# A change to a kernel

A Trainium2 kernel in raw Bass. Each change is traced through the code before it is run; then its result is given, and at the end why.

## The inputs

From the reference program:

~~~python
D_MODEL = 1024
BATCH = 1
SEQ = 256
DEPTH = 2
D_MIX = D_MODEL
MLA_HEADS = 8
NOPE_DIM = 64
ROPE_DIM = 32
V_DIM = 64
QK_DIM = NOPE_DIM + ROPE_DIM
Q_RANK = 256
KV_RANK = 128
MLA_WIDTH = MLA_HEADS * V_DIM
LRU_WIDTH = D_MIX - MLA_WIDTH
LRU_BLOCKS = 8
LRU_BLOCK = LRU_WIDTH // LRU_BLOCKS
CONV_WIDTH = 4
LRU_C = 8.0
IN_SPLITS = (Q_RANK, Q_RANK + KV_RANK, Q_RANK + KV_RANK + ROPE_DIM,
             Q_RANK + KV_RANK + ROPE_DIM + LRU_WIDTH)
IN_COLS = Q_RANK + KV_RANK + ROPE_DIM + 2 * LRU_WIDTH
D_FF = 2816
N_EXPERTS = 8
TOP_K = 2
D_FF_EXPERT = 3584
N_DENSE = (DEPTH + 1) // 2
N_MOE = DEPTH // 2
ROPE_THETA = 10000.0
Q_BLOCK = 128
EPS = 1e-6
kernel_name = "hymba_mla_rglru_moe_adaln_trunk"
~~~

The reference program's inputs, by name, type and shape:

~~~text
x: float32 [1, 256, 1024]
c: float32 [1, 1024]
positions: int32 [1, 256]
w_ada: float32 [2, 2, 1024, 3072]
b_ada: float32 [2, 2, 3072]
norm_gain: float32 [2, 2, 1024]
w_in: float32 [2, 1024, 1440]
latent_gain: float32 [2, 384]
w_q_up: float32 [2, 256, 768]
w_kv_up: float32 [2, 128, 1024]
q_gain: float32 [2, 96]
k_gain: float32 [2, 96]
conv_w: float32 [2, 4, 512]
conv_b: float32 [2, 512]
w_a: float32 [2, 8, 64, 64]
b_a: float32 [2, 512]
w_x: float32 [2, 8, 64, 64]
b_x: float32 [2, 512]
lru_lambda: float32 [2, 512]
out_gain: float32 [2, 1024]
w_out: float32 [2, 1024, 1024]
ffn_w_gate: float32 [1, 1024, 2816]
ffn_w_up: float32 [1, 1024, 2816]
ffn_w_down: float32 [1, 2816, 1024]
router_w: float32 [1, 1024, 8]
moe_w_gate: float32 [1, 8, 1024, 3584]
moe_w_up: float32 [1, 8, 1024, 3584]
moe_w_down: float32 [1, 8, 3584, 1024]
~~~

## The kernel

This version passes the check below. Parts that the changes do not touch are left out, as marked.

~~~python
from contextlib import ExitStack
import numpy as np
import concourse.bass as bass
from concourse import mybir
from concourse.alu_op_type import AluOpType as ALU
F32 = mybir.dt.float32
F32R = mybir.dt.float32r
I32 = mybir.dt.int32
U32 = mybir.dt.uint32
ACT = mybir.ActivationFunctionType
AX = mybir.AxisListType.X
P = 128
# ... lines 13 to 15 left out
GELU_B = float(np.sqrt(2.0 / np.pi))
# ... lines 17 to 21 left out
def cody_waite():
    c1 = 6.28125
    c2 = float(np.round((TWO_PI - c1) * 2.0 ** 21) / 2.0 ** 21)
    return c1, c2, float(np.float32(TWO_PI - c1 - c2))
def trunk(nc, x_in, c_in, pos_in, w_ada, b_ada, norm_gain, w_in, latent_gain, w_q_up, w_kv_up, q_gain, k_gain,
          conv_w, conv_b, w_a, b_a, w_x, b_x, lru_lambda, out_gain, w_out, ffn_gate, ffn_up, ffn_down,
          router_w, moe_gate, moe_up, moe_down, out):
    _, SEQ, D = x_in.shape
# ... lines 30 to 43 left out
    NE = router_w.shape[2]
    D_FFE = moe_gate.shape[3]
    LAT = Q_RANK + KV_RANK + ROPE
    NT = SEQ // P
    KD = D // P
# ... lines 49 to 53 left out
    SCALE = float(QK) ** -0.5
    assert NT == 2 and KD == 8 and LT == 4 and H == 8 and V == 64 and D_FF % FW == 0 and D_FFE % EW == 0
    assert DEPTH == 2 and Q_RANK == 256 and KV_RANK == 128
    inv_freq = [float(np.float32(1e4) ** np.float32(-2 * i / ROPE)) for i in range(HALF)]
    with ExitStack() as ctx:
        def sb(name, cols, dt=F32):
            return ctx.enter_context(nc.sbuf_tensor(name, [P, cols], dt))
        def two_views(name, cols):
            with nc.sbuf_tensor(f"{name}_r", [P, cols], F32R) as rounded:
                pass
            return sb(name, cols), rounded
        sems = {}
        def sem(name):
            if name not in sems:
                sems[name] = ctx.enter_context(nc.semaphore(name))
            return sems[name]
        ps = ctx.enter_context(nc.psum_tensor("ps", [P, 8, 512], F32))
        PIECE = KD * EW
        HALFP = PIECE // 2
        arena = sb("arena", SLOTS * PIECE)
        CELL = 3 * D
# ... lines 75 to 77 left out
        x = sb("x", NT * D)[:, :].rearrange("p (t d) -> p t d", t=NT)
        hT, hTr = (v[:, :].rearrange("p (k n) -> p k n", k=KD) for v in two_views("hT", KD * SEQ))
        F, Fr = two_views("F", 3724)
        ident = sb("ident", P)
        identr = ctx.enter_context(nc.sbuf_tensor("identr", [P, P], F32R))
        gainc = sb("gainc", 6)
        nm2 = sb("nm2", 2 * LT)
        ones = sb("ones", P)
        zero = sb("zero", 2)
        iota = sb("iota", SEQ + 1)
        colA = sb("colA", 126)
        colB = sb("colB", 96)
        adav = sb("adav", 4 * 24)[:, :].rearrange("p (a n) -> p a n", a=4)
        adaA = sb("adaA", 4 * KD)[:, :].rearrange("p (a n) -> p a n", a=4)
        cact = sb("cact", KD)
        hb = sb("hb", 16)
        m2ls = sb("m2ls", 2 * LT)
        st = sb("st", 48)
        rs = sb("rs", 48)
        mx = sb("mx", 2 * H)
        den = sb("den", 2 * H)
        mark = sb("mark", 16)
        posm = sb("posm", NT * NE)[:, :].rearrange("p (t e) -> p t e", t=NT)
# ... lines 101 to 106 stand in the diff
        wl = splitr[:, SPLITS * HALFP:].rearrange("p (s n) -> p s n", s=SPLITS)
        tokens, tokensr = two_views("tokens", 3 * D)
        def part(buf, at, *dims):
            n = int(np.prod(dims))
            v = buf[:, at:at + n]
            if len(dims) == 1:
                return v
            names = "abcd"[:len(dims)]
            return v.rearrange(f"p ({' '.join(names)}) -> p {' '.join(names)}",
                               **{k: d for k, d in zip(names[1:], dims[1:])})
        xn = part(F, 0, NT, D)
        gr = part(F, 0, LT, SEQ)
        cT = part(F, 1024, 3, SEQ)
        xp = part(F, 1792, LT, SEQ + TAPS - 1)
        maskr = part(Fr, 2828, P)
        mask = part(F, 2956, P)
        gains = part(F, 3084, 4, ROPE)
        rt = part(F, 3212, 2, NT, 2, ROPE)
        cs = part(F, 3468, NT, 2, HALF)
        rw = part(F, 3532, KD, NE)
        tri = part(F, 3596, P)
# ... lines 128 to 141 left out
        osb = part(F, 1792, NT, H, V)
        yx = part(F, 1792, 2, 512)
# ... lines 144 to 154 left out
        f_tg = part(F, 0, FT * SEQ)
        f_hid = part(F, FT * SEQ, FT * SEQ)
        hh = part(tokensr, 0, KD, SEQ)
        hl = hTr
        fh = part(tokensr, KD * SEQ, 2, FT * SEQ)
        fl = part(Fr, 2 * FT * SEQ, 2, FT * SEQ)
        hTh = part(tokensr, 0, KD, P)
        hTl = part(tokensr, KD * P, KD, P)
        fTs = part(tokensr, 2 * KD * P, 2, EFT * P)
        hnat = part(F, 0, NT, D)
        e_tg = part(F, 2048, EW)
        e_hid = part(F, 2560, EW)
        fTs_last = part(Fr, 2048, 2, EFT * P)
# ... lines 168 to 175 stand in the diff
        rowbuf = part(work, 12800, 512)
        cpad = part(work, 17728, KD, 63)
        pick = part(work, 18232, 8)
        gacc = lq.rearrange("p i n -> p (i n)")
        ynat = hT[:, 0:KD // 2, :].rearrange("p k n -> p (k n)")
        moe_gate_acc = part(tokens, 2 * D, D)
        moe_gate_bias = tokens[0:1, 0:D]
        gate_row = hT[:, KD // 2:KD, :].rearrange("p k n -> p (k n)")
        pos_i = sb("pos_i", NT, I32)
        pos_f = sb("pos_f", NT)
# ... lines 186 to 190 left out
        def place(cell, cols):
            if cell < CELLS:
                return arena[:, cell * CELL:cell * CELL + cols]
            if cell < TOKENS:
                return split[:, (cell - SPLIT0) * CELL:(cell - SPLIT0) * CELL + cols]
            return tokens[:, 0:cols]
# ... lines 197 to 211 left out
        GATE = (((0, 1, 1, 2 * D), (1, 1, 2, 2 * D), (2, 1, TOKENS, 2 * D), (3, 3, 5, 0), (6, 2, 6, 0)),
# ... lines 213 to 258 left out
        for kind, a, i, cell, _ in fills:
# ... lines 260 to 262 left out
        for kind, a, i, cell, _ in late:
# ... lines 264 to 274 left out
        def ada_cols(a):
            return 2 * D if a < 2 else 3 * D
        ffn_gate_bias = place(0, CELL)[0:1, 2 * D:]
# ... lines 278 to 282 left out
        def gate_home(a):
            return place(0, CELL)[:, 2 * D:] if a == 0 else place(11, CELL)[:, 2 * D:]
# ... lines 285 to 302 left out
        def bank2(b, n=2):
            return ps[:, b:b + n, :].rearrange("p b n -> p (b n)")
# ... lines 305 to 314 left out
        def _(sp):
            sp.dma_start(x[:, :, :], x_in[0].rearrange("(t p) d -> p t d", p=P)).then_inc(sem("x_in"), 16)
            def piece(i, e):
                kind, c = pieces[i]
                at = piece_slot(i) * PIECE
                es = bass.ds(e, 1)
                if kind == "d":
                    src = moe_down[0, es, c * EW:(c + 1) * EW, :].rearrange("e (f p) n -> p (e f) n", p=P)
                    dst = part(arena, at, EFT, D)
# ... lines 324 to 328 left out
            for n, (kind, a, i, cell, waits) in enumerate(fills):
# ... lines 330 to 336 left out
                if kind == "ffn":
                    f = slice(i * FW, (i + 1) * FW)
                    for u, src, dims in (("g", ffn_gate[0][:, f].rearrange("(k p) f -> p k f", p=P), (KD, FW)),
                                         ("u", ffn_up[0][:, f].rearrange("(k p) f -> p k f", p=P), (KD, FW)),
                                         ("d", ffn_down[0][f, :].rearrange("(f p) n -> p f n", p=P), (FT, D))):
# ... lines 342 to 350 left out
                elif kind == "bias":
                    sp.dma_start(gate_home(a), b_ada[a // 2, a % 2, 2 * D:].unsqueeze(0).broadcast_to([P, D]))\
# ... lines 353 to 357 left out
                elif kind == "wout":
                    n = min(3, KD - 3 * i)
                    sp.dma_start(part(place(cell, n * D), 0, n, D),
                                 w_out[a, i * 3 * P:(i * 3 + n) * P, :].rearrange("(k p) n -> p k n", p=P))\
                        .then_inc(s, 16)
                else:
                    sp.dma_start(wq, w_q_up[a].rearrange("(k p) n -> p k n", p=P)).then_inc(s, 16)
                    sp.dma_start(wkv, w_kv_up[a]).then_inc(s, 16)
                    for g, w in enumerate((w_a, w_x)):
                        pair = w[a].rearrange("(i two) r c -> two r i c", two=2)
                        for two in range(2):
                            r = slice(64 * two, 64 * two + 64)
# ... lines 370 to 378 left out
            passes = sp.value_load(meta[0:1, COUNT:COUNT + 1], min_val=NE, max_val=2 * NE)
            AHEAD = (SPLITS + 1) // 2
            rest(1, sp.value_load(meta[0:1, 1:2], min_val=0, max_val=NE - 1), 0, AHEAD)
            with sp.Fori(1, passes) as p:
                e, e_next = (sp.value_load(meta[0:1, bass.ds(q, 1)], min_val=0, max_val=NE - 1) for q in (p, p + 1))
# ... lines 384 to 390 left out
        def _(pool):
# ... lines 392 to 410 left out
            for l in range(DEPTH):
# ... lines 412 to 418 left out
                g.memset(wbd[:, 0, :, :], 0.0).then_inc(sem("pad"), 1)
                g.memset(wbd[:, 1, :, :], 0.0).then_inc(sem("pad"), 1)
                g.memset(xp[:, :, 0:TAPS - 1], 0.0).then_inc(sem("pad"), 1)
                pool.wait_ge(sem("pad"), 3 * (l + 1))
                g.memset(mark[:, 0:1], 0.0).then_inc(sem("wbd_zero"), 1)
                if l == 0:
                    for kind, a, k, cell, waits in late:
                        for name, value in waits:
                            pool.wait_ge(sem(name), value)
                        if kind == "gate":
                            dst, src = gate_piece(a, k)
                            g.dma_start(dst, src).then_inc(sem("late_gate_in"), 16)
                            continue
                        if kind == "bias":
                            g.dma_start(ffn_gate_bias, b_ada[0, 1, 2 * D:].unsqueeze(0))\
                                .then_inc(sem("late_bias_in"), 16)
                            continue
                        g.dma_start(place(cell, 3 * D), w_ada[a // 2, a % 2, k * P:(k + 1) * P, :])\
                            .then_inc(late_sem(cell), 16)
            pool.wait_ge(sem("ada_red"), 4)
            g.dma_start(moe_gate_bias, b_ada[1, 1, 2 * D:].unsqueeze(0)).then_inc(sem("late_bias_in"), 16)
            pool.wait_ge(sem("hnat_ps"), 2)
            g.memset(swT, 0.0).then_inc(sem("no_outputs"), 1)
            g.memset(ynat, 0.0).then_inc(sem("no_outputs"), 1)
            g.iota(w_row[:, :, 1:2], pattern=[[P, NT], [1, 1]], base=0, channel_multiplier=1,
                   allow_small_or_imprecise_dtypes=True).then_inc(sem("no_outputs"), 1)
            pool.wait_ge(sem("no_outputs"), 3)
            g.memset(mark[:, 3:4], 0.0).then_inc(sem("y_sb"), 1)
            pool.wait_ge(sem("hnat"), 2)
            g.dma_start(h_rows.rearrange("(t p) d -> p t d", p=P), hnat).then_inc(sem("late_bias_in"), 16)
            pool.wait_ge(sem("meta"), 1)
# ... lines 450 to 459 stand in the diff
            tr = nc.tensor.transpose
            def ada_rows(k):
                w = place(wait_fill(pe, "ada", 0, k), 2 * D)
                for r in range(4):
                    last = mm(ps[32 * r:32 * r + 32, 7, :], cpad[:, k, 31 - r:63 - r], w[:, 512 * r:512 * r + 512],
                              start=k == 0, stop=k == KD - 1, skip_group_check=True)
                last.then_inc(sem("ada_row"), 1)
            def row_columns(rows, bank):
                for i in range(4):
                    last = mm(ps[:, bank, 8 * i:8 * i + 8], rows[:, i * P:(i + 1) * P], pick, start=True, stop=True)
                return last
            def ada_columns(acc, js, bank, last_step):
                pe.wait_ge(sem("ada_step"), last_step)
                for j in js:
                    last = mm(ps[:, bank, j:j + 96], acc[:, j * P:(j + 1) * P], ones[:, 0:96],
# ... lines 475 to 488 left out
            def gate_row_sums(acc, bank):
                for half in range(2):
                    last = mm(ps[:, bank + half, :], ones[:, :], acc[:, 512 * half:512 * half + 512], start=True, stop=True)
# ... lines 492 to 504 left out
            def mixer(l):
# ... lines 506 to 516 left out
                else:
                    tile_transposes(2, 0)
                    pe.wait_ge(sem("x_new"), 2 * NT)
                    gate_row_sums(place(0, CELL)[:, 2 * D:], 6)
# ... lines 521 to 526 left out
                def latents(t, k):
                    return mm(ps[:, 4 + t, 0:LAT], hT[:, k, t * P:(t + 1) * P], win(k, 0, LAT),
                              start=(k == 0), stop=(k == KD - 1), skip_group_check=True)
                def recurrent(which, k):
                    b0 = (6, 0)[which]
                    for i in range(LT):
                        c0 = LAT + which * LRU + i * P
                        last = mm(ps[:, b0 + i // 2, (i % 2) * SEQ:(i % 2 + 1) * SEQ], win(k, c0, c0 + P),
# ... lines 535 to 622 left out
                pe.wait_ge(sem("xr"), l + 1)
# ... lines 624 to 663 left out
                parts = [part(place(wait_fill(pe, "wout", l, i), 3 * D), 0, 3, D) for i in range(3)]
# ... lines 665 to 689 left out
            def dense():
                norm_transposes(1, lambda: ada_reduce(place(TOKENS, 3 * D), 2 * KD, 0, step["ada", 1, KD - 1]))
                def triple(out_, w, xh, xl, first, last_):
                    h, lo = (s[:, w[0], w[1]:w[1] + P] for s in (wh, wl))
                    mm(out_, h, xh, start=first, stop=False, skip_group_check=True)
                    mm(out_, h, xl, start=False, stop=False, skip_group_check=True)
                    return mm(out_, lo, xh, start=False, stop=last_, skip_group_check=True)
                def down_triple(out_, xh, xl, at, first, last_):
                    b, c0 = at
                    h, lo = wh[:, b, c0:c0 + 512], wl[:, b, c0:c0 + 512]
                    mm(out_, xh, h, start=first, stop=False, skip_group_check=True)
                    mm(out_, xh, lo, start=False, stop=False, skip_group_check=True)
                    return mm(out_, xl, h, start=False, stop=last_, skip_group_check=True)
                for n, (kind, c) in enumerate(units):
                    if n == len(units) - 1:
# ... lines 705 to 707 left out
                        ada_reduce(place(0, 3 * D), 2 * KD, 0, step["ada", 2, KD - 1])
                    pe.wait_ge(sem("f_lo"), n + 1)
                    if kind == "d":
                        pe.wait_ge(sem("fl"), c + 1)
                        for t in range(NT):
                            for half in range(2):
                                for f in range(FT):
                                    fs = slice(f * SEQ + t * P, f * SEQ + (t + 1) * P)
                                    last = down_triple(ps[:, 4 + 2 * t + half, :], fh[:, c % 2, fs], fl[:, c % 2, fs],
                                                       (n % SPLITS, f * D + half * 512), c == 0 and f == 0,
# ... lines 718 to 731 left out
            def experts():
                def logits(t):
                    for k in range(KD):
                        last = mm(ps[:, 2 + t, 0:NE], hT[:, k, t * P:(t + 1) * P], rw[:, k, :],
# ... lines 736 to 738 left out
                for i in range(SPLITS):
                    mm(ps[:, 0, 0:1], ident[:, :], zero[:, 0:1], start=True, stop=True).then_inc(sem("w_used"), 1)
# ... lines 741 to 752 left out
                    last.then_inc(sem("hnat_ps"), 1)
                pe.wait_ge(sem("chosen"), 1)
                both = rs[:, 0:NT * NE]
                first = rs[:, 0:NE].unsqueeze(1).broadcast_to([P, 2, NE])
                mm(ps[:, 2, 0:2 * NE], tri, both, start=True, stop=False, skip_group_check=True)
                mm(ps[:, 2, NE:3 * NE].rearrange("p (a e) -> p a e", a=2), ones[:, :], first, start=False, stop=False,
                   skip_group_check=True)
                mm(ps[:, 2, 2 * NE:3 * NE], ones[:, :], rs[:, NE:2 * NE], start=False, stop=True, skip_group_check=True)\
# ... lines 761 to 766 left out
                passes = pe.value_load(meta[0:1, COUNT:COUNT + 1], min_val=NE, max_val=2 * NE)
# ... lines 768 to 770 left out
            def gather(p):
                pe.wait_ge(sem("sel"), p + 1)
                for k in range(KD):
                    for t in range(NT):
                        last = mm(ps[:, 2 + k // 4, (k % 4) * P:(k % 4 + 1) * P], hnat[:, t, k * P:(k + 1) * P],
# ... lines 776 to 778 left out
            def slot_rows(p):
                pe.wait_ge(sem("sel"), p + 1)
                for t in range(NT):
                    last = mm(ps[:, 7, 0:1], sel[:, t, :], w_row[:, t, 1:2], start=(t == 0), stop=(t == NT - 1))
# ... lines 783 to 789 left out
            def weights(p):
                for t in range(NT):
                    tr(ps[:, 7, t * P:(t + 1) * P], sel[:, t, :], ident[:, :])
                for t in range(NT):
# ... lines 794 to 809 stand in the diff
                for t in range(NT):
                    for half in range(2):
                        mm(ps[:, 2 - 2 * t + half, :], swT[:, t * P:(t + 1) * P],
                           ynat[:, half * 512:(half + 1) * 512], start=True, stop=True)\
                            .then_inc(sem("last_ps"), 1)
            def one_pass(p):
                def triple(out_, xh, xl, at, n, first, last_):
                    b, c0 = at
                    h, lo = wh[:, b, c0:c0 + n], wl[:, b, c0:c0 + n]
                    mm(out_, xh, h, start=first, stop=False, skip_group_check=True)
                    mm(out_, xh, lo, start=False, stop=False, skip_group_check=True)
                    return mm(out_, xl, h, start=False, stop=last_, skip_group_check=True)
                for j in range(HP):
                    kind, c = pieces[j // 2]
# ... lines 824 to 834 stand in the diff
                        for f in range(EFT // 2):
                            ff = half * EFT // 2 + f
                            for n in range(2):
                                last = triple(ps[:, 4 + n, :], *(x_[:, ff * P:(ff + 1) * P] for x_ in fT_parts(c)),
                                              (j % SPLITS, f * D + n * 512), 512, c == 0 and ff == 0,
                                              c == ECHUNKS - 1 and ff == EFT - 1)
                    else:
                        for k in range(KD // 2):
                            kk = half * KD // 2 + k
# ... lines 844 to 851 stand in the diff
                        turn_rows(p + 1)
                    if j in turn_after:
                        c = turn_after[j]
                        pe.wait_ge(sem("e_hid"), p * ECHUNKS + c + 1)
                        if c == 1:
                            pe.wait_ge(sem("swT"), p + 1)
# ... lines 858 to 877 left out
        def _(act):
# ... lines 879 to 893 left out
            for l in range(DEPTH):
                for i, v in enumerate((q_gain, k_gain)):
                    act.dma_start(gains[:, 2 * l + i, :], v[l:l + 1, NOPE:QK].broadcast_to([P, ROPE]))\
# ... lines 897 to 906 left out
            A(identr[:, :], ident[:, :], ACT.Copy).then_inc(sem("a_set"), 1)
            A(maskr, mask, ACT.Copy).then_inc(sem("a_set"), 1)
# ... lines 909 to 920 left out
            def norm(n, meanwhile=None):
# ... lines 922 to 928 left out
                if n == 0:
                    act.wait_ge(sem("ada_row"), KD)
                    A(rowbuf, ps[:, 7, :], ACT.Copy).then_inc(sem("row_sb"), 1)
# ... lines 932 to 944 left out
            def mixer(l):
                norm(2 * l)
                for t in range(NT):
                    act.wait_ge(sem("cn"), 2 * l + t + 1)
                    for i, (a, b) in enumerate(((0, Q_RANK), (Q_RANK, RAW), (RAW, LAT))):
                        last = A(sq[:, t, a:b], cn[:, t, a:b], ACT.Square, scale=float((b - a) ** -0.5),
# ... lines 951 to 955 left out
                A(xp[:, :, TAPS - 1:], bank2(6).rearrange("p (i n) -> p i n", i=LT), ACT.Copy).then_inc(sem("xp"), 1)
# ... lines 957 to 962 left out
                A(gr, bank2(0).rearrange("p (i n) -> p i n", i=LT), ACT.Copy).then_inc(sem("rec_sb"), 1)
                act.wait_ge(sem("rec_sb"), l + 1)
                A(lq, gr, ACT.Square).then_inc(sem("g_sq"), 1)
                def squares(t):
                    bq, bk = ((4, 2), (6, 0))[t]
                    n = 2 * l + t
                    kv = bank2(bk).rearrange("p (h n) -> p h n", h=H)
# ... lines 970 to 976 left out
                    A(v_sb[:, t, :].rearrange("p (h n) -> p h n", h=H), kv[:, :, NOPE:NOPE + V], ACT.Copy,
                      scale=rs[:, 33 + 3 * t:34 + 3 * t]).then_inc(sem("v"), 1)
                def turned_q(t, bq):
                    act.wait_ge(sem("qkT_ps"), 4 * l + 2 * t + 1)
                    A(qT[0:QK, :, t * P:(t + 1) * P], ps[0:QK, bq:bq + 2, :].rearrange("p b (h n) -> p (b h) n", h=4),
                      ACT.Copy, scale=gainc[0:QK, 4 + l:5 + l]).then_inc(sem("qT"), 1)
# ... lines 983 to 987 left out
                A(kT[0:QK, :, 0:P], ps[0:QK, 2:4, :].rearrange("p b (h n) -> p (b h) n", h=4), ACT.Copy)\
# ... lines 989 to 997 left out
                def exps(n, buf, b0, keys, at, heads):
                    act.wait_ge(sem("nmax"), 3 * l + n + 1)
                    per = 512 // keys
                    for h in heads:
                        src = ps[:, b0 + (h - heads[0]) // per, (h % per) * keys:(h % per + 1) * keys]
# ... lines 1003 to 1010 left out
                A(PT[:, 1, 4:8, :].rearrange("p h n -> p (h n)"), ps[:, 0, :], ACT.Copy).then_inc(sem("pT_a"), 1)
                act.wait_ge(sem("rg"), 2 * l + 1)
                for i in range(LT):
                    m = slice(l * LT + i, l * LT + i + 1)
                    last = A(lr[:, i, :], la[:, i, :], ACT.Exp, bias=nm2[:, m], scale=nm2[:, m])
                last.then_inc(sem("lt"), 1)
                for i in range(LT):
                    m = slice(l * LT + i, l * LT + i + 1)
# ... lines 1019 to 1023 left out
                for i in range(2):
                    last = A(mT[:, i, :], ps[:, 0, i * SEQ:(i + 1) * SEQ], ACT.Copy,
# ... lines 1026 to 1036 left out
                for i in range(LT):
                    last = A(mT[:, LT + i, :], lx[:, i, :], ACT.Copy,
# ... lines 1039 to 1042 left out
                if l == 1:
                    act.wait_ge(sem("piece0_in"), 16)
                    act.wait_ge(sem("wout_done"), 12)
                    A(wh[:, 0, :], piece_half(0), ACT.Copy).then_inc(sem("w_hi"), 1)
            def dense():
                def high(n):
                    kind, c = units[n]
                    act.wait_ge(sem(f"ffn_{kind}{c % 3}_in"), 16 * (c // 3 + 1))
                    if n >= SPLITS:
                        act.wait_ge(sem("f_wused"), n - SPLITS + 1)
                    A(wh[:, n % SPLITS, :], unit(kind, c), ACT.Copy).then_inc(sem("f_hi"), 1)
                norm(1, lambda: high(0))
                for half, ready in enumerate(("hT_act", "hT_dve")):
                    act.wait_ge(sem(ready), 2)
                    A(hh[:, 4 * half:4 * half + 4, :], hT[:, 4 * half:4 * half + 4, :], ACT.Copy)\
                        .then_inc(sem("hh"), 1)
                high(1)
                high(2)
                for n, (kind, c) in enumerate(units):
                    if kind == "u":
# ... lines 1063 to 1065 left out
                        A(fh[:, c % 2, :], f_hid, ACT.Copy).then_inc(sem("fh"), 1)
# ... lines 1067 to 1069 left out
                A(gacc, bank2(2), ACT.Copy).then_inc(sem("gate_row"), 1)
            def experts():
                norm(3)
                high(0, 1)
                for t in range(NT):
                    act.wait_ge(sem("hnat_ps"), t + 1)
                    A(hnat[:, t, :], bank2(4 + 2 * t), ACT.Copy).then_inc(sem("hnat"), 1)
                act.wait_ge(sem("grow_ps"), 4)
                A(gate_row, bank2(0), ACT.Copy).then_inc(sem("gate_row"), 1)
# ... lines 1079 to 1083 left out
                passes = act.value_load(meta[0:1, COUNT:COUNT + 1], min_val=NE, max_val=2 * NE)
                with act.Fori(0, passes) as p:
                    one_pass(p)
            def high(p, j):
# ... lines 1088 to 1091 left out
                A(wh[:, j % SPLITS, :], piece_half(j), ACT.Copy).then_inc(sem("w_hi"), 1)
            def high_h(p):
                for half in range(2):
                    act.wait_ge(sem("gath_ps"), 2 * p + half + 1)
                    A(hTh[:, half * 4:half * 4 + 4, :].rearrange("p k n -> p (k n)"), ps[:, 2 + half, :], ACT.Copy)\
# ... lines 1097 to 1107 stand in the diff
                    if j in silu_after:
                        c = silu_after[j]
                        act.wait_ge(sem("w_used"), p * HP + j + 1 + SPLITS)
                        A(e_tg, ps[:, 2 * (c % 2), :], ACT.Tanh, scale=0.5).then_inc(sem("e_tanh"), 1)
                    if j in turn_after:
                        act.wait_ge(sem("fT_ps"), p * ECHUNKS + turn_after[j] + 1)
                        A(fT_parts(turn_after[j])[0], ps[:, 6 + turn_after[j] % 2, :], ACT.Copy)\
# ... lines 1115 to 1125 left out
        def _(dve):
            v = nc.vector
            chain = [0]
            def link(ins):
                chain[0] += 1
                ins.then_inc(sem("dve"), 1)
                dve.wait_ge(sem("dve"), chain[0])
            roots = [0]
            def steps(kind, a, ks):
                for k in ks:
# ... lines 1136 to 1139 left out
                    else:
# ... lines 1141 to 1145 left out
                        w = place(cell, CELL)[:, at + (k - k0) * D:at + (k - k0 + 1) * D]
# ... lines 1147 to 1160 left out
            def normalise(n, t):
                dve.wait_ge(sem("ss_n"), 2 * n + t + 1)
                rstd(1, 1.0 / D, t)
# ... lines 1164 to 1181 left out
            v.tensor_reduce(pick, ident.rearrange("p (g r) -> p r g", g=4)[:, 0:8, :], AX, ALU.add)\
# ... lines 1183 to 1236 left out
            def gate_broadcast(a, bank):
                dve.wait_ge(sem("grow_ps"), a + 1)
                dve.wait_ge(sem("bias_in"), 16 * (a // 2 + 1))
                v.tensor_tensor(gate_home(a), bank2(bank), gate_home(a), ALU.add).then_inc(sem("gate_ok"), 1)
# ... lines 1241 to 1263 left out
            def down_update(t, half):
# ... lines 1265 to 1268 left out
                cols = slice(512 * half, 512 * half + 512)
# ... lines 1270 to 1275 left out
            def bc(col, n):
                return col.unsqueeze(2).broadcast_to([P, col.shape[1], n])
# ... lines 1278 to 1292 left out
            def mixer(l):
# ... lines 1294 to 1328 left out
                def taps(ws):
                    for w in ws:
# ... lines 1331 to 1336 left out
                        else:
                            last.then_inc(sem("xr"), 1)
# ... lines 1339 to 1384 left out
                v.tensor_copy(PT[:, 0, :, :].rearrange("p h n -> p (h n)"), bank2(4)).then_inc(sem("pT_d"), 1)
# ... lines 1386 to 1395 left out
                def heads_out(t):
                    dve.wait_ge(sem("o_ps"), 2 * l + t + 1)
                    v.tensor_tensor(osb[:, t, :, :], ps[:, 6 + t, :].rearrange("p (h n) -> p h n", h=H),
                                    bc(den[:, (1 - t) * H:(2 - t) * H], V), ALU.mult).then_inc(sem("o_sb"), 1)
# ... lines 1400 to 1427 left out
                def update(t, half, n, scale):
                    bank = (4 + 2 * t + half, 2 * t + half)[n]
                    cols = slice(512 * half, 512 * half + 512)
# ... lines 1431 to 1466 left out
            def dense():
                def low(n):
                    dve.wait_ge(sem("f_hi"), n + 1)
                    v.tensor_tensor(wl[:, n % SPLITS, :], unit(*units[n]), wh[:, n % SPLITS, :].bitcast(F32),
                                    ALU.subtract).then_inc(sem("f_lo"), 1)
                norm(1, lambda: low(0))
                dve.wait_ge(sem("hT_dve"), 2)
                for half in range(2):
                    hs = slice(4 * half, 4 * half + 4)
                    dve.wait_ge(sem("hh"), half + 1)
                    v.tensor_tensor(hl[:, hs, :], hT[:, hs, :], hh[:, hs, :].bitcast(F32), ALU.subtract)\
# ... lines 1478 to 1480 left out
                for n, (kind, c) in enumerate(units):
                    if kind == "u":
# ... lines 1483 to 1489 left out
                        v.tensor_tensor(fl[:, c % 2, :], f_hid, fh[:, c % 2, :].bitcast(F32), ALU.subtract)\
# ... lines 1491 to 1511 left out
            def experts():
                evacuate_tile(3, 1)
                top = part(F, 2560, NT, 8)
                idx = part(F, 2576, NT, 8).bitcast(U32)
                idf = part(F, 2592, NT, 2)
                one = part(F, 2600, NT, 2, 8)
                for t in range(NT):
                    dve.wait_ge(sem("lg_ps"), t + 1)
                    lg = st[:, 16 + 8 * t:24 + 8 * t]
                    link(v.tensor_copy(lg, ps[:, 2 + t, 0:NE]))
# ... lines 1522 to 1524 left out
                link(v.tensor_tensor(one.rearrange("p t r e -> p (t r) e"),
                                     iota[:, 0:NE].unsqueeze(1).broadcast_to([P, 2 * NT, NE]),
                                     idf.rearrange("p t r -> p (t r)").unsqueeze(2).broadcast_to([P, 2 * NT, NE]),
                                     ALU.is_equal))
                chosen = rs[:, 0:NT * NE]
                v.tensor_tensor(chosen.rearrange("p (t e) -> p t e", t=NT), one[:, :, 0, :], one[:, :, 1, :],
                                ALU.add).then_inc(sem("chosen"), 1)
                v.tensor_tensor(st[:, 8:10].unsqueeze(2), top[:, :, 1:2], top[:, :, 0:1], ALU.subtract)\
# ... lines 1533 to 1535 left out
                link(v.scalar_tensor_tensor(out=posm.rearrange("p t e -> p (t e)"), in0=ps[:, 2, 0:NT * NE], scalar=1.0,
                                            in1=chosen, op0=ALU.add, op1=ALU.mult))
                per = part(F, 2724, NE)
                inc = part(F, 2716, NE)
                v.tensor_scalar(per, ps[:, 2, 2 * NE:3 * NE], float(P), 1.0, ALU.is_gt, ALU.add)
                for t in range(NT):
                    last = v.tensor_scalar(sel[:, t, :], iota[:, 1:P + 1], posm[:, t, 0:1], None, ALU.is_equal)
                last.then_inc(sem("sel"), 1)
                dve.wait_ge(sem("sel"), 1)
                link(v.tensor_tensor_scan(inc, ones[:, 0:NE], per, 0.0, ALU.mult, ALU.add))
                link(v.tensor_copy(meta[:, COUNT:], inc[:, NE - 1:NE]))
                started = part(F, 2732, TABLE, NE)
                starts = part(F, 2872, TABLE, NE)
                pass_of = iota[:, 0:TABLE].unsqueeze(2).broadcast_to([P, TABLE, NE])
                ends = inc.unsqueeze(1).broadcast_to([P, TABLE, NE])
                link(v.tensor_tensor(started, ends, pass_of, ALU.is_le))
                link(v.tensor_tensor(starts, started, ends, ALU.mult))
                expert_of = part(F, 3012, TABLE)
                first_of = part(F, 3032, TABLE)
                link(v.tensor_reduce(expert_of, started, AX, ALU.add))
                link(v.tensor_reduce(first_of, starts, AX, ALU.max))
                link(v.tensor_scalar(expert_of, expert_of, float(NE - 1), None, ALU.min))
                link(v.tensor_tensor(first_of, iota[:, 0:TABLE], first_of, ALU.subtract))
                link(v.tensor_scalar(first_of, first_of, 1.0, None, ALU.min))
                link(v.tensor_copy(meta[:, 0:TABLE], expert_of))
                link(v.tensor_copy(meta[:, TABLE:COUNT], first_of))
# ... lines 1562 to 1579 stand in the diff
                        v.tensor_tensor(x[:, t, cols], x[:, t, cols], ps[:, 2 - 2 * t + half, :], ALU.add)\
                            .then_inc(sem("x_final"), 1)
            def low(p, j):
                dve.wait_ge(sem("w_hi"), p * HP + j + 1)
                v.tensor_tensor(wl[:, j % SPLITS, :], piece_half(j), wh[:, j % SPLITS, :].bitcast(F32),
                                ALU.subtract).then_inc(sem("w_lo"), 1)
            def low_h(p):
                for half in range(2):
                    dve.wait_ge(sem("hT_hi"), 2 * p + half + 1)
                    v.tensor_tensor(hTl[:, half * 4:half * 4 + 4, :].rearrange("p k n -> p (k n)"),
                                    ps[:, 2 + half, :],
                                    hTh[:, half * 4:half * 4 + 4, :].rearrange("p k n -> p (k n)").bitcast(F32),
                                    ALU.subtract).then_inc(sem("hT_lo"), 1)
            def select(p):
                e = dve.value_load(meta[0:1, bass.ds(p, 1)], min_val=0, max_val=NE - 1)
                second = dve.value_load(meta[0:1, bass.ds(p + TABLE, 1)], min_val=0, max_val=1)
                slots = iota[:, bass.ds(second * P + 1, P)]
# ... lines 1597 to 1612 stand in the diff
                    if j in silu_after:
                        c = silu_after[j]
                        dve.wait_ge(sem("e_tanh"), p * ECHUNKS + c + 1)
# ... lines 1616 to 1621 left out
                    if j in turn_after:
                        c = turn_after[j]
                        dve.wait_ge(sem("fT_hi"), p * ECHUNKS + c + 1)
                        high, low_ = fT_parts(c)
                        v.tensor_tensor(low_, ps[:, 6 + c % 2, :], high.bitcast(F32), ALU.subtract)\
# ... lines 1627 to 1632 stand in the diff
                    if j == HP - 1:
                        dve.wait_ge(sem("w_used"), (p + 1) * HP + SPLITS)
                        dve.wait_ge(sem("swT"), p + 1)
                        v.scalar_tensor_tensor(out=ynat, in0=bank2(4), scalar=w_slot, in1=gate_row, op0=ALU.mult,
                                               op1=ALU.mult).then_inc(sem("y_sb"), 1)
# ... lines 1638 to 1647 left out
def kernel(**inputs):
# ... lines 1649 to 1652 left out
    for name in _INS:
        a = np.ascontiguousarray(inputs[name])
        arrays[f"in_{name}"] = a
        args.append(nc.dram_tensor(f"in_{name}", a.shape, mybir.dt.from_np(a.dtype), kind="ExternalInput").ap())
    shape = arrays["in_x"].shape
    args.append(nc.dram_tensor("out_x", shape, F32, kind="ExternalOutput").ap())
# ... lines 1659 to 1661 left out
~~~

## The check

Each version is built for the chip and then run in the instruction-level simulator with its race detector on. The run must end, and the outputs must be finite and agree with the reference within bounds. A version can fail by a data race, a semaphore race, a deadlock, NaN or inf, wrong values, a read of memory that it has not written, or a refusal by the build. The simulator fills memory that was never written with NaN and refuses most reads of bytes that still belong to an earlier tile.

## Change 1, to the kernel above

~~~diff
--- before.py
+++ after.py
@@ -101,6 +101,8 @@
         wts = sb("wts", NT * NE)[:, :].rearrange("p (t e) -> p t e", t=NT)
         meta = sb("meta", 2 * (2 * NE + 1) + 1, I32)
         slot_row = sb("slot_row", 1, U32)
+        out_row = sb("out_row", 2 * NT, U32)
+        y_rows = nc.dram_tensor("y_rows", (2 * NE, P, D), F32, kind="Internal").ap()
         h_rows = nc.dram_tensor("h_rows", (SEQ, D), F32, kind="Internal").ap()
         split, splitr = two_views("split", 2 * SPLITS * HALFP)
         wh = splitr[:, 0:SPLITS * HALFP].rearrange("p (s n) -> p s n", s=SPLITS)
@@ -168,8 +170,6 @@
         sel = part(F, 3072, NT, P)
         swTr = part(Fr, 3328, NT * P)
         swT = swTr.bitcast(F32)
-        yh = part(tokensr, 2 * KD * P, D)
-        yl = part(Fr, 2048, D)
         w_row = rs[:, 32:36].rearrange("p (t c) -> p t c", t=NT)
         w_slot = rs[:, 36:37]
         hrow = part(F, 0, D)
@@ -450,10 +450,21 @@
             pool.wait_ge(sem("late_bias_in"), 48)
             passes = pool.value_load(meta[0:1, COUNT:COUNT + 1], min_val=NE, max_val=2 * NE)
             with pool.Fori(0, passes) as p:
+                pool.wait_ge(sem("y_sb"), p + 1)
+                g.dma_start(y_rows[bass.ds(p, 1)].rearrange("o p d -> p (o d)"), ynat).then_inc(sem("y_out"), 16)
                 pool.wait_ge(sem("slot_row"), p + 1)
                 pool.value_load(meta[0:1, bass.ds(p, 1)], min_val=0, max_val=NE - 1)
                 g.indirect_dma_start(hrow, None, h_rows, bass.IndirectOffsetOnAxis(ap=slot_row[:, 0:1], axis=0))\
                     .then_inc(sem("hrow"), 16)
+            flat = y_rows.rearrange("o p d -> (o p) d")
+            pool.wait_ge(sem("out_row"), 1)
+            for r in range(2):
+                for t in range(NT):
+                    if r:
+                        pool.wait_ge(sem("x_add"), 16 * NT)
+                    g.indirect_dma_start(x[:, t, :], None, flat,
+                                         bass.IndirectOffsetOnAxis(ap=out_row[:, 2 * t + r:2 * t + r + 1], axis=0),
+                                         compute_op=ALU.add).then_inc(sem("x_add"), 16)
         @block.tensor
         def _(pe):
             mm = nc.tensor.matmul
@@ -794,16 +805,6 @@
                     last = mm(ps[:, 7, NT * P:NT * P + 1], sel[:, t, :], w_row[:, t, 0:1], start=(t == 0),
                               stop=(t == NT - 1))
                 last.then_inc(sem("swT_ps"), 1)
-            def spread(p):
-                pe.wait_ge(sem("yl"), p + 1)
-                pe.wait_ge(sem("hT_lo"), 2 * p + 2)
-                for t in range(NT):
-                    rows = swTr[:, t * P:(t + 1) * P]
-                    for half in range(2):
-                        cols = slice(half * 512, (half + 1) * 512)
-                        mm(ps[:, 2 + 2 * t + half, :], rows, yh[:, cols], start=True, stop=False)
-                        last = mm(ps[:, 2 + 2 * t + half, :], rows, yl[:, cols], start=False, stop=True)
-                    last.then_inc(sem("spread_ps"), 1)
             def last_spread(p):
                 pe.wait_ge(sem("y_sb"), p + 1)
                 pe.wait_ge(sem("hT_lo"), 2 * p + 2)
@@ -824,11 +825,9 @@
                     half = j % 2
                     if kind == "g" and c == 0:
                         pe.wait_ge(sem("hT_lo"), 2 * p + half + 1)
-                    if kind == "g" and c == 1 and half == 0:
-                        pe.wait_ge(sem("x_add"), 2 * p + 1)
                     if kind == "d" and half == 0:
                         if c == 0:
-                            pe.wait_ge(sem("x_add"), 2 * p + 2)
+                            pe.wait_ge(sem("y_sb"), p + 1)
                         pe.wait_ge(sem("fT_lo"), p * ECHUNKS + c + 1)
                     pe.wait_ge(sem("w_lo"), p * HP + j + 1)
                     if kind == "d":
@@ -844,8 +843,6 @@
                             last = triple(ps[:, 2 * (c % 2) + (kind == "u"), :], hTh[:, kk, :], hTl[:, kk, :],
                                           (j % SPLITS, k * EW), EW, kk == 0, kk == KD - 1)
                     last.then_inc(sem("w_used"), 1)
-                    if j == 2:
-                        spread(p)
                     if j == ROWS_AFTER:
                         slot_rows(p + 1)
                     if j == GATHER_AFTER:
@@ -1097,11 +1094,7 @@
                         .then_inc(sem("hT_hi"), 1)
             def one_pass(p):
                 for j in range(HP):
-                    if j == 0:
-                        act.wait_ge(sem("y_sb"), p + 1)
-                        A(yh, ynat, ACT.Copy).then_inc(sem("yh"), 1)
                     if j == 3:
-                        act.wait_ge(sem("spread_ps"), 2 * p + 2)
                         act.wait_ge(sem("swT_ps"), p + 1)
                         A(swTr, ps[:, 7, 0:NT * P], ACT.Copy)
                         A(w_slot, ps[:, 7, NT * P:NT * P + 1], ACT.Copy).then_inc(sem("swT"), 1)
@@ -1562,18 +1555,38 @@
                 dve.wait_ge(sem("w_exp"), 1)
                 link(v.tensor_scalar(st[:, 10:12], st[:, 8:10], 0.5, 0.5, ALU.mult, ALU.add))
                 link(v.tensor_scalar(st[:, 8:10], st[:, 8:10], -0.5, 0.5, ALU.mult, ALU.add))
+                shares = part(F, 2732, NT, 2, NE)
                 for r, w in ((0, st[:, 8:10]), (1, st[:, 10:12])):
-                    last = v.tensor_tensor(one[:, :, r, :], one[:, :, r, :], bc(w, NE), ALU.mult)
+                    last = v.tensor_tensor(shares[:, :, r, :], one[:, :, r, :], bc(w, NE), ALU.mult)
                 link(last)
-                link(v.tensor_tensor(wts, one[:, :, 0, :], one[:, :, 1, :], ALU.add))
+                link(v.tensor_tensor(wts, shares[:, :, 0, :], shares[:, :, 1, :], ALU.add))
                 v.tensor_copy(w_row[:, :, 0:1], wts[:, :, 0:1]).then_inc(sem("meta"), 1)
                 low_h(0)
                 low(0, 1)
                 low(0, 2)
+                first_slot = part(F, 2764, NE)
+                slot_of = part(F, 2772, NT, NE)
+                of_both = part(F, 2788, NT, 2, NE)
+                slot = part(F, 2820, NT, 2)
+                kept = part(F, 2824, NT, 2)
+                most = part(F, 2828, 1)
+                link(v.tensor_tensor(first_slot, inc, per, ALU.subtract))
+                link(v.scalar_tensor_tensor(out=slot_of, in0=first_slot.unsqueeze(1).broadcast_to([P, NT, NE]),
+                                            scalar=float(P), in1=posm, op0=ALU.mult, op1=ALU.add))
+                for r in range(2):
+                    last = v.tensor_tensor(of_both[:, :, r, :], one[:, :, r, :], slot_of, ALU.mult)
+                link(last)
+                link(v.tensor_reduce(slot.rearrange("p t r -> p (t r)"), of_both.rearrange("p t r e -> p (t r) e"), AX,
+                                     ALU.add))
+                link(v.tensor_scalar(most, inc[:, NE - 1:NE], float(P), -float(P), ALU.mult, ALU.add))
+                link(v.tensor_scalar(kept, slot, most, None, ALU.is_le))
+                link(v.scalar_tensor_tensor(out=slot, in0=slot, scalar=float(P - 1), in1=kept, op0=ALU.add, op1=ALU.mult))
+                v.tensor_copy(out_row[:, :], slot.rearrange("p t r -> p (t r)")).then_inc(sem("out_row"), 1)
                 passes = dve.value_load(meta[0:1, COUNT:COUNT + 1], min_val=NE, max_val=2 * NE)
                 with dve.Fori(0, passes) as p:
                     one_pass(p)
                 for t in range(NT):
+                    dve.wait_ge(sem("x_add"), 16 * 2 * NT)
                     for half in range(2):
                         dve.wait_ge(sem("last_ps"), 2 * t + half + 1)
                         cols = slice(512 * half, 512 * half + 512)
@@ -1597,16 +1610,8 @@
                 for t in range(NT):
                     v.tensor_scalar(sel[:, t, :], slots, posm[:, t, bass.ds(e, 1)], None, ALU.is_equal)
                 v.tensor_copy(w_row[:, :, 0:1], wts[:, :, bass.ds(e, 1)]).then_inc(sem("sel"), 1)
-            def add(p, t):
-                dve.wait_ge(sem("spread_ps"), 2 * p + t + 1)
-                v.tensor_tensor(x[:, t, :], x[:, t, :], bank2(2 + 2 * t), ALU.add).then_inc(sem("x_add"), 1)
             def one_pass(p):
                 for j in range(HP):
-                    if j == 0:
-                        dve.wait_ge(sem("yh"), p + 1)
-                        v.tensor_tensor(yl, ynat, yh.bitcast(F32), ALU.subtract).then_inc(sem("yl"), 1)
-                    if j in (2, 3):
-                        add(p, j - 2)
                     if j == 10:
                         dve.wait_ge(sem("swT_ps"), p + 1)
                         select(p + 1)
@@ -1627,6 +1632,7 @@
                             .then_inc(sem("fT_lo"), 1)
                     if j == ROWS_AFTER + 2:
                         dve.wait_ge(sem("row_ps"), p + 1)
+                        dve.wait_ge(sem("y_out"), 16 * (p + 1))
                         v.tensor_copy(slot_row[:, 0:1], ps[:, 7, 0:1]).then_inc(sem("slot_row"), 1)
                     if j == SPLIT_H_AFTER:
                         low_h(p + 1)
~~~

### Trace

1. Hunks in order.
- Setup: adds `out_row` (SBUF, 4 U32 columns) and `y_rows` (DRAM, 16 x 128 x 1024); `yh` and `yl` go.
- Pool: each trip writes `ynat` to `y_rows[p]` (`y_out` +16). After the loop, four accumulating gathers go into `x` (`x_add` +16 each).
- PE: `spread` (banks 2 to 5) goes; the `x_add` wait before chunk 1 goes; the first down wait becomes `y_sb >= p + 1`.
- ACT: the `y_sb` wait, the `yh` copy and the `spread_ps` wait go.
- DVE setup: `shares` replaces weighting of `one` in place; slot arithmetic fills `out_row`; the final adds wait for `x_add` 64.
- DVE pass: `yl` and `add` go; a `y_out` wait precedes the `slot_row` copy.

2. Index arithmetic. `ynat` at the start of trip p holds pass p-1's result, and zeros at p=0, from `g.memset(ynat, 0.0)`. So `y_rows[0]` is zeros and `y_rows[q+1]` is pass q. Expert e starts at pass `inc - per`, and `posm` counts from 1. A token at position m has row (first + 1)*128 + m - 1 = first*128 + m + 127. The code computes `slot = first*128 + posm`, then adds `P - 1` = 127: equal. For first=0, m=1 the row is 128, the first row of `y_rows[1]`. For m=129 it is 256, slot 0 of the second pass.

3. Does the last pass get counted twice or read unwritten? With passes=8, trips 0..7 write blocks 0..7, which hold passes -1..6. `most` = 8*128-128 = 896. Pass 7 has slots 897..1024, so `kept` is 0 and the row is 0, a zero row. Pass 6's last is 896, kept, row 1023, the last row of block 7. Pass 7 is left to `last_spread`, which uses `swT` and `ynat`. With 16 passes the top row is 2047, within 2048 rows. Each token meets every result once.

4. Weights. `ynat` already holds the bank 4-5 result times `w_slot` times `gate_row`, so plain addition is right. `one` must be unweighted in `of_both`; the change writes products to `shares`, and `wts` sums those. `of_both` masks `slot_of` by the one-hot, so one term survives per (t, r). The column is `2*t + r`, matching `slot.rearrange("p t r -> p (t r)")`.

5. Scratch in F. `shares` 2732..2764, `first_slot` ..2772, `slot_of` ..2788, `of_both` ..2820, `slot` ..2824, `kept` ..2828, `most` 2828. These overlay `started` (2732..2868), whose last reader is the linked reduction. `inc` 2716..2724, `per` 2724..2732 and `one` 2600..2632 are untouched. Could another engine overwrite them while DVE still computes? ACT's `e_tg` is 2048..2560, below all of them. `e_hid` (2560..3072) follows `e_tanh` on DVE's own queue in the loop, and `fTs_last` comes after that chunk. No overlap in time. Dependent operations pass through `link`, with waits between them as the Trainium skill's Vector page requires for same-engine read-after-write.

6. `ynat` buffer reuse. Pool reads it after `y_sb >= p + 1`: value 1 from the pool mark at p=0, one more from DVE per pass. DVE overwrites it at `j == HP - 1`. Before that, at `ROWS_AFTER + 2`, it waits `y_out >= 16*(p+1)`. That branch stands before the `HP - 1` branch in the body, and the index must fall inside the pass for `slot_row` to be made at all. The read is finished before the overwrite.

7. Does this wait close a cycle? Pool at p needs `y_sb` p+1, made in the previous pass, issues the DMA, then waits `slot_row`. DVE needs that DMA, then gives `slot_row`. No cycle.

8. Are the `y_rows` writes landed before the gathers? Pool has no direct `y_out` wait. Its last `slot_row >= passes` follows DVE's wait for `y_out` 16*passes. The full count means landed, by the Trainium skill's page on DMA. One DMA is in flight on that semaphore at a time.

9. Accumulating gathers. For r=0 the two tiles are disjoint. Before r=1 the wait is 16*2=32, both full increments. The second wait in r=1 is already met. DVE waits 64 before adding to `x`. The DMA page warns of lost additions between accumulates on the same bytes; the 32 and 64 waits separate them. A repeated source row 0 is only a read. Accumulate on a GpSimd-issued DMA is the path that page allows. Earlier DVE writes of `x` precede `out_row`, on which Pool waits.

10. PE banks. Chunk 1 writes banks 2 and 3, formerly guarded by `x_add`. Their earlier readers are `high_h` and `low_h`; PE waits `hT_lo` 2p+1 and 2p+2 at the two halves of chunk 0, and DVE's low part follows ACT's copy. Banks 4 and 5 were last read by DVE for `ynat`, and `y_sb >= p + 1` is exactly that read. At p=0 the readers are the ACT `hnat` copies; the `hnat` wait on PE is in left-out lines, though gather 0 reads `hnat` and feeds `hT_lo`.

11. `w_slot`. ACT writes it at j=3 of pass p+1; DVE reads it at the end of pass p. The removed `y_sb` wait ordered these directly. Does another chain? The diff's line numbers place no `low` call between `select(p + 1)` and the `HP - 1` branch, so it lies after the `ynat` instruction, in lines 1638 to 1647. The prologue issues `low` for units up to 2, so the look-ahead is three. At iteration HP-1 DVE therefore issues `low(p+1, 2)` after `ynat`. PE unit 2 waits for that `w_lo`. ACT must have issued `high(p+1, 5)` at iteration 2, which reuses the slot of unit 2 and needs its `w_used`; that wait is in left-out lines, but the reuse distance demands it. ACT's j=3 then follows `ynat`, DVE being strict FIFO.

12. `swTr`. Its in-loop reader `spread` is gone, so dropping `spread_ps` frees nothing still in use. `last_spread` waits `y_sb` for the final pass, and DVE gave that after `swT`. The `fTs` area that `yh` shared has only its own chunk users.

13. Legality. `most` is a [P,1] fp32 scalar, the shapes [P,2,2] and [P,2,8] agree, and `out_row` is U32 like `slot_row`. The store is plain fp32, and the `ds(p, 1)` view merges a size-1 axis. Growth is 16 bytes per partition.

14. The riskiest new access is the `w_slot` overwrite, closed by the `low` look-ahead through `w_used`, partly in left-out lines. Next is the gather from `y_rows`, closed by `dve.wait_ge(sem("y_out"), 16 * (p + 1))`. No fault stands; a pass is expected, with the hidden ACT order as the remaining doubt.

Verdict before the run: it passes the check (chance of passing: 76 in 100).

### Result

The version failed with a data race.

~~~text
RaceCondition: Single-core race (core 0)
WRITE(F_r) without proper synchronization with prior op WRITE(F_r) which is Pool instruction #54, but this WRITE is only synchronized with Pool instructions through #52.
Prior Instruction I-489 :  PL Memset wait:S[hnat_ps]>=2 out=[dt.float32@F_r_set+3328:[[3724, 128], [1, 256]]] mode=Const constant=0  update:S[no_outputs]++1
Current Instruction I-4045 : ACT Activation wait:S[swT_ps]>=R[Activation_tmp_4042] out=[dt.float32r@F_r_set+3328:[[3724, 128], [1, 256]]] in=[dt.float32@ps_set+3584:[[4096, 128], [1, 256]], 0, 1, 0] func=ActivationFunctionType.Copy 
  Fil
~~~

## Trying a fix

The prior write is Pool #54, I-489, `g.memset(swT, 0.0)`; the current one is ACT's I-4045, `A(swTr, ps[:, 7, 0:NT * P], ACT.Copy)`. Both cover 256 columns from F_r 3328, but ACT is ordered only after Pool #52. The message is cut at "Fil". The old `act.wait_ge(sem("y_sb"), p + 1)` at j == 0 supplied the order: Pool gives the first `y_sb` after `no_outputs` reaches 3, so after that memset. The change removed it with the `yh` copy; `swT_ps` carries no such order. Step 12 counted readers, not this earlier writer. One repair puts the Pool edge before the ACT copy. Waiting for `y_sb` at j == 3 also restores the direct order before the `w_slot` overwrite, which deleting the memset would not.

~~~diff
--- before.py
+++ after.py
@@ -1096,4 +1096,5 @@
                 for j in range(HP):
                     if j == 3:
+                        act.wait_ge(sem("y_sb"), p + 1)
                         act.wait_ge(sem("swT_ps"), p + 1)
                         A(swTr, ps[:, 7, 0:NT * P], ACT.Copy)
~~~

At p=0 the wait orders ACT after all three `no_outputs` memsets; later it follows DVE's `ynat` result and `w_slot` read. The next `y_sb` increment waits for `swT`, given after this wait, so the count cannot race. No cycle is expected, since the former version waited for the same value earlier in the pass. No space is added. The remaining risk is a second fault in the indirect accumulation or an order hidden in left-out lines. Chance of passing: 80 in 100.

The patched version passed the check.

The pass confirms that ACT's copy into `swTr` lacked an order after Pool's memset; the patched version was not run on a chip. The wait cures that. The forecast's "all three `no_outputs` memsets" is false: they are two memsets and an iota. No run shows that `w_slot` needed the wait. Removing the unused `swT` memset and lowering the `no_outputs` count that Pool waits for is another possible repair for the reported pair.

## Why change 1 failed

The deciding rule, which the check applies here, is that two writes to the same bytes from different engines need a semaphore order, even when nothing reads the first value in between. Before the change ACT met Pool through `y_sb` at j == 0. The deleted `spread_ps` wait depended on the same chain, because `spread` needed `yl`, which needed `yh`.

On a chip (not run) the printed code shows no harm. The memset finishes before PE's first down unit of pass 0, and the one printed reader left, `last_spread`, uses the final pass's copy, at least seven passes later.

The trace in hindsight. Step 12 went wrong: "dropping `spread_ps` frees nothing still in use". It looked for readers of `swTr` and assumed they were the only other accesses. The other writer is printed beside the `ynat` memset that step 2 quoted. Listing what ACT's deleted `y_sb` wait ordered, Pool's three `no_outputs` instructions, would have exposed it; step 11 followed that wait only for `w_slot`. Step 12's last sentence is false as well: `moe_gate_acc`, `part(tokens, 2 * D, D)`, covers the same columns as `fTs` and `yh`. No message named that overlay.

Step 14's "No fault stands" was false for the same reason. It ranked `w_slot` as the riskiest access, and the message did not name it. Step 11 leaned on an unprinted `low` placement and an unprinted `w_used` wait, so the printed lines alone do not settle its chain. The patched version orders that overwrite directly, so its pass does not settle the chain either.

Step 3's row arithmetic recounts correctly, as do the scratch bounds of step 5 and the 16 bytes of step 13. Step 3 kept every gathered row inside the blocks that the trips write, but it did not ask how the check treats the other blocks, although `flat` spans all sixteen. The patched version leaves those blocks as they were and passed.

To carry over. When a change deletes a consumer and the waits beside it, list every earlier read and write on other engines that those waits ordered, initialising memsets included. Check that each remaining access to the same bytes by another engine still has a semaphore path from them, wherever one of the two is a write, and in PSUM each one to the same bank and quadrant, reads against reads included.
